# A change to a kernel

A Trainium2 kernel in raw Bass for eight cores. Each change is traced through the code before it is run; then its result is given, and at the end why.

## The inputs

From the reference program:

~~~python
D_MODEL = 2048
BATCH = 1
SEQ = 512
DEPTH = 1
CONV_CH = D_MODEL // 2
ATTN_WIDTH = D_MODEL - CONV_CH
HEAD_DIM = 128
N_HEADS = ATTN_WIDTH // HEAD_DIM
CONV_GROUPS = CONV_CH // HEAD_DIM
CONV_WIDTH = 31
DILATED_PATTERNS = ((128, 1), (512, 4), (2048, 16))
FFN_DIM = 5632
FFN_CONV_WIDTH = 3
IN_COLS = 2 * CONV_CH + 3 * ATTN_WIDTH
RMS_EPS = 1e-6
LN_EPS = 1e-5
NEG_BIG = -1e30
kernel_name = "hybrid_conformer_dilated_attn_encoder"
_drawn_inputs = setup_inputs
def setup_inputs(seed: int = 0) -> dict:
    key = jax.random.key(seed)
    ks = jax.random.split(key, 16)
    f32 = jnp.float32
    nrm = lambda k, shape, scale: jax.random.normal(k, shape, f32) * scale
    return {
        "x": nrm(ks[0], (BATCH, SEQ, D_MODEL), 1.0),
        "norm1_g": 1.0 + nrm(ks[1], (D_MODEL,), 0.02),
        "w_in": nrm(ks[2], (D_MODEL, IN_COLS), D_MODEL ** -0.5),
        "conv_dw_w": nrm(ks[3], (CONV_WIDTH, CONV_CH), CONV_WIDTH ** -0.5),
        "conv_dw_b": nrm(ks[4], (CONV_CH,), 0.01),
        "conv_ln_g": 1.0 + nrm(ks[5], (CONV_CH,), 0.02),
        "conv_ln_b": nrm(ks[6], (CONV_CH,), 0.01),
        "q_norm_g": 1.0 + nrm(ks[7], (HEAD_DIM,), 0.02),
        "k_norm_g": 1.0 + nrm(ks[8], (HEAD_DIM,), 0.02),
        "w_out": nrm(ks[9], (D_MODEL, D_MODEL), D_MODEL ** -0.5),
        "norm2_g": 1.0 + nrm(ks[10], (D_MODEL,), 0.02),
        "w_up": nrm(ks[11], (D_MODEL, 2 * FFN_DIM), D_MODEL ** -0.5),
        "ffn_dw_w": nrm(ks[12], (FFN_CONV_WIDTH, 2 * FFN_DIM), FFN_CONV_WIDTH ** -0.5),
        "ffn_dw_b": nrm(ks[13], (2 * FFN_DIM,), 0.01),
        "w_down": nrm(ks[14], (FFN_DIM, D_MODEL), FFN_DIM ** -0.5),
    }
def setup_inputs(seed=0):
    import zlib
    import numpy as np
    out = dict(_drawn_inputs(seed))
    spreads = {}
    factors = {'norm1_g': 4.828,
     'conv_dw_b': 21.359,
     'conv_ln_g': 16.969,
     'conv_ln_b': 33.968,
     'q_norm_g': 8.0,
     'k_norm_g': 8.0,
     'norm2_g': 4.09,
     'ffn_dw_b': 8.0}
    for name, (base, spread) in spreads.items():
        noise = np.random.default_rng([zlib.crc32(name.encode()), seed]).standard_normal(out[name].shape)
        drawn = base * np.exp(spread * noise) if base else spread * noise
        out[name] = __import__('jax').numpy.asarray(drawn.astype(out[name].dtype))
    for name, factor in factors.items():
        out[name] = (out[name] * factor).astype(out[name].dtype)
    return out
~~~

## The kernel

This version passes the check below. Parts that the changes do not touch are left out, as marked.

~~~python
from contextlib import ExitStack
import numpy as np
import concourse.bass as bass
from concourse import mybir
ALU = mybir.AluOpType
ACT = mybir.ActivationFunctionType
AXIS = mybir.AxisListType
F32 = mybir.dt.float32
F32R = mybir.dt.float32r
FLOAT_MAX = 3.0e38
CORES = 8
P = 128
S = 512
D = 2048
DT = D // P
ROWS = S // CORES
TAPS = 31
HALO = TAPS // 2 + 1
QROWS = ROWS + 2
GROWS = ROWS + 2 * HALO
Q0 = HALO - 1
KEYS = S // P
C = D // 2
CT = C // P
HEADS = 8
HB = 4
F = 5632
FT = F // P
KC = 4
NCOL = 512
HALF = KC // 2 * NCOL
GROUPS = F // NCOL
OUT_COLS = D // NCOL
RMS_EPS, LN_EPS = 1e-6, 1e-5
PATTERNS = ((128, 1), (512, 4), (2048, 16))
C_OUT = DT // KC * 5 * C // NCOL
C_FFN = C_OUT + DT // KC * OUT_COLS
LATE_DOWN = 3
def with_down(g):
    return 0 < g <= GROUPS - LATE_DOWN
def gate_chunk(g):
    return C_FFN if g == 0 else value_end(g - 1) + with_down(g - 1)
def value_end(g):
    return gate_chunk(g) + (2 * DT // KC + OUT_COLS - 1 if with_down(g) else 2 * DT // KC)
def down_end(g):
    if with_down(g + 1):
        return value_end(g + 1) + 1
    return value_end(GROUPS - 1) + OUT_COLS * (g - GROUPS + LATE_DOWN + 1)
CHUNKS = down_end(GROUPS - 1)
UNITS = 2 * CHUNKS
LEAD = 4
SPLITS = 5
WARM_UP = 7
FIRST = 8
BASE_SLOTS = 4
TOKEN_SLOTS = 6
P_G1 = 0
P_G2 = P_G1 + DT
P_CW = P_G2 + DT
P_CB = P_CW + CT * TAPS
P_LG = P_CB + CT
P_LB = P_LG + CT
P_QG = P_LB + CT
P_KG = P_QG + 1
P_FW = P_KG + 1
P_FB = P_FW + 2 * FT * 3
P_ALL = P_FB + 2 * FT
K_ID = 0
K_DIST = K_ID + P
K_LOGN = K_DIST + S
K_MEAN = K_LOGN + S
K_GMASK = K_MEAN + 1
K_QMASK = K_GMASK + 1
K_SUM = K_QMASK + 1
K_ALL = K_SUM + QROWS
SLOPES = [-2.0 ** (-8.0 * (h + 1) / HEADS) for h in range(HEADS)]
# ... lines 77 to 93 left out
        for kg in range(4):
            plan.append(("up_value", g, kg, GROUPS + g))
            if with_down(g):
                plan.append(("down", g - 1, g - 1, kg))
    for g in range(GROUPS - LATE_DOWN, GROUPS):
        plan += [("down", g, g, n) for n in range(OUT_COLS)]
    assert len(plan) == CHUNKS
    return plan
S_TOKENS = BASE_SLOTS
S_KEY_ROWS, S_KEY_HIGH, S_KEY_LOW, S_CONV, S_V_HIGH, S_V_LOW, S_MIX = range(
    S_TOKENS + TOKEN_SLOTS, S_TOKENS + TOKEN_SLOTS + 7)
SLOTS = S_MIX + 1
SLOT_ORDER = [0, 1, 2, 4, 5, S_V_HIGH, S_V_LOW, S_CONV, 3, S_KEY_ROWS, 6, 7, 8, 9, S_KEY_HIGH, S_KEY_LOW]
LATER_ORDER = SLOT_ORDER + [S_MIX]
RESIDUAL_AFTER = C_OUT + len(SLOT_ORDER)
def slot_plan():
    used, last, plan = [0] * SLOTS, {}, []
    for c in range(CHUNKS):
        if c < C_OUT:
            slot = c % BASE_SLOTS
        elif c < C_OUT + len(SLOT_ORDER):
            slot = SLOT_ORDER[c - C_OUT]
        else:
            slot = LATER_ORDER[(c - C_OUT - len(SLOT_ORDER)) % len(LATER_ORDER)]
        used[slot] += 1
        plan.append((slot, used[slot], last.get(slot)))
        last[slot] = c
    return plan
def hybrid_encoder_layer(nc, x_t, x_rows, w_in, w_out, w_up, w_down, params, consts, out):
    plan, slots = chunk_plan(), slot_plan()
    with ExitStack() as ctx:
        def sem(name):
            return ctx.enter_context(nc.semaphore(name))
        start = -(-nc.sbuf_base // 32) * 32
        def place(name, shape, dt, offset):
            size = 4 * int(np.prod(shape[1:]))
            assert offset % 32 == 0 and start + offset + size <= nc.sbuf_usable_end, (
                name, start + offset + size - nc.sbuf_usable_end)
            return nc.alloc_sbuf_tensor_at(name, shape, dt, offset=start + offset), -(-(offset + size) // 32) * 32
# ... lines 133 to 152 left out
        def place_slot(slot, offset):
            raw_slots[slot], end = place(f"w_raw{slot}", [P, KC * NCOL], F32, offset)
            return end
# ... lines 156 to 161 left out
        x_raw, _ = place("x_raw", [P, DT, S], F32, o)
# ... lines 163 to 168 left out
        x_sq, _ = place("x_squares", [P, DT, S], F32, r)
# ... lines 170 to 172 left out
        k_sq, _ = place("k_squares", [P, KEYS, NCOL], F32, r)
# ... lines 174 to 188 left out
        assert e <= o
        place_slot(S_V_HIGH, r)
        place_slot(S_V_LOW, r + slot_bytes)
        up_rows, e = place("up_rows", [P, 2, NCOL], F32, ffn_first)
        down_rows, _ = place("down_rows", [P, 2, NCOL], F32, ffn_first)
        up_conv, e = place("up_conv", [P, 2, KC * ROWS], F32, e)
        gate_act, e = place("gate_act", [P, KC * ROWS], F32, e)
        gated, e = place("gated", [P, KC * ROWS], F32, e)
        assert e <= ffn_first + slot_bytes
        hid, e = place("hidden_parts", [P, 2, KC, 2 * ROWS], F32R, ffn_second)
        up_mid, e = place("up_middle_tap", [P, 2, KC * ROWS], F32, e)
        square_out, e = place("square_out", [P, NCOL], F32, e)
        assert e <= ffn_second + slot_bytes
        last = place_slot(S_CONV, o)
        glu_t, o = place("glu_t", [P, CT, GROWS], F32, o)
        q_sq, _ = place("q_squares", [P, C], F32, o)
        conv_rows, o = place("conv_rows", [P, C], F32, o)
        conv, o = place("conv", [P, CT, QROWS], F32, o)
        assert last <= o
        q_rows, _ = place("q_rows", [P, C], F32, o)
        last = place_slot(S_MIX, o)
        mix_high, o = place("mix_high", [P, DT, QROWS], F32R, o)
        tap_prod, e = place("tap_products", [P, 2, KC, QROWS], F32, o)
        prod_sum, e = place("tap_product_sum", [P, KC, QROWS], F32, e + 4 * HB * QROWS)
        mix_low, o = place("mix_low", [P, DT, QROWS], F32R, o)
        assert e <= o and last <= o
        res, last = place("residual_rows", [P, D], F32, o)
        q_high, o = place("q_high", [P, HEADS, QROWS], F32R, o)
        q_low, o = place("q_low", [P, HEADS, QROWS], F32R, o)
        bias, o = place("bias", [P, S], F32, o)
        probs, o = place("probs", [P, 2, S], F32, o)
        assert last <= o
        acc = ctx.enter_context(nc.psum_tensor("acc", [P, 4, S], F32))
        turn = ctx.enter_context(nc.psum_tensor("turn", [P, 2, S], F32))
        side = ctx.enter_context(nc.psum_tensor("side", [P, 2, S], F32))
        score, attn_o = side[:, 0, :], side[:, 1, :]
        ident = con[:, K_ID:K_ID + P]
        def param(c):
            return par[:, c:c + 1]
        def raw(c):
            return raw_slots[slots[c][0]]
        def tokens(j):
            return x_first[:, j, :] if j < FIRST else x_raw[:, j, :]
        def v_tile(b, hh, blk):
            if b:
                return (t[:, hh, P * blk:P * (blk + 1)] for t in (late_high, late_low))
            return (t[:, blk, P * hh:P * (hh + 1)] for t in (v_high, v_low))
        def v_rows(b, part, blk):
            if b:
                return (late_high, late_low)[part][:, :, P * blk:P * (blk + 1)]
            return (v_high, v_low)[part][:, blk, :].rearrange("p (h n) -> p h n", n=P)
        def by_head(rows):
            return rows.rearrange("p (h n) -> p h n", n=P)
        def tiles(bank, width):
            return bank[:, 0:KC * width].rearrange("p (t n) -> p t n", n=width)
        def flat_tiles(t):
            return t.rearrange("p (t n) -> p t n", n=ROWS)
# ... lines 246 to 261 left out
        conv_turned, conv_rows_ready, centred, ln_squared, ln_ready, ln_turned, swish_done = (sem(n) for n in (
            "conv_turned", "conv_rows_ready", "centred", "ln_squared", "ln_ready", "ln_turned", "swish_done"))
        conv_high_ready, conv_low_ready = sem("conv_high_ready"), sem("conv_low_ready")
        q_rows_ready, q_squared, q_scaled, q_turned, q_high_ready, q_low_ready = (sem(n) for n in (
            "q_rows_ready", "q_squared", "q_scaled", "q_turned", "q_high_ready", "q_low_ready"))
# ... lines 267 to 269 left out
        bias_ready, score_made, max_ready, exp_done, sum_inverted, probs_ready = (sem(n) for n in (
            "bias_ready", "score_made", "max_ready", "exp_done", "sum_inverted", "probs_ready"))
        probs_turned, probs_high_ready, probs_low_ready = (sem(n) for n in (
            "probs_turned", "probs_high_ready", "probs_low_ready"))
        pv_done, heads_high_ready, heads_low_ready = sem("pv_done"), sem("heads_high_ready"), sem("heads_low_ready")
# ... lines 275 to 281 left out
        def arrivals(c):
            return 16 * slots[c][1]
        def splits_for(u):
            return u + 1 + min(u + 1, KC // 2)
        def unit_after(stage, i):
            return 2 * max(c for c in range(CHUNKS) if plan[c][0:2] == (stage, i)) + 2
        X_SPLIT = (None, None, None, None, 3, 3, 8, 9)
        X_SQUARE = {2: (0, 1), 8: (2,), 9: (3,)}
        SQUARED = (0, 1, 4, 5, 6, 2, 7, 3)
        X_ADD, X_STATS = {8: (1, 4), 9: (5, 6), 12: (2,), 14: (7, 3)}, 16
        ADDED = sum(X_ADD.values(), ())
        K_OUT = 17
        GLU_END = [unit_after("gate", j) for j in range(2)]
        GLU_TURN = [u + 1 for u in GLU_END]
        CONV = {30: 2, 31: 3, 36: 4, 37: 3, 46: 3, 47: 3,
                50: 4, 51: 2, 58: 1, 59: 3, 64: 2, 65: 1, 70: 1}
        Q_END = [unit_after("q", j) for j in range(2)]
        Q_NORM = [Q_END[0], Q_END[1] + 1]
        Q_TURN = [Q_END[0] + 2, Q_END[1] + 3]
        K_SQUARE, K_PREP, K_SCALE, K_TURN = (24, 72), (25, 72), (29, 73), ((31, 36), (74, 75))
        SCORE = [[64, 65, 66, 70], [75, 76, 77, 78]]
        PROBS = [[66, 68, 70, 72], [77, 78, 79, 82]]
        PV = [[73, 73, 74, 74], [81, 82, 84, 87]]
        LN_TURN, LN_BACK = (71, 72), 74
        X2_ADD = [2 * (C_OUT + 3 * OUT_COLS + n + 1) for n in range(OUT_COLS)]
        X2_TURN = [u + 2 for u in X2_ADD]
        UP_END = [(2 * gate_chunk(g) + 8, 2 * value_end(g)) for g in range(GROUPS)]
        UP_TURN = [(gate + 2, value + 2) for gate, value in UP_END]
        UP_TAPS = [[[turned + t // (part + 1) for t in range(KC)] for part, turned in enumerate(UP_TURN[g])]
                   for g in range(GROUPS)]
        UP_LAST_TAP = [[taps[-1] + 1 for taps in UP_TAPS[g]] for g in range(GROUPS)]
        GATE_ACT = [last[0] + 3 for last in UP_LAST_TAP]
        GATED = [last[1] for last in UP_LAST_TAP]
        HID_HIGH = [max(gated + 3, 2 * down_end(g - 2) if g >= 2 else 0) for g, gated in enumerate(GATED)]
        HID_LOW = [high + 1 for high in HID_HIGH]
        DOWN_END = [2 * (down_end(GROUPS - 2) + n + 1) for n in range(OUT_COLS - 1)]
        def token_scale(blk):
            return root[:, N_X, blk:blk + 1]
        block = ctx.enter_context(nc.Block())
        @block.sync
        def _(sp):
            def fetch(c):
# ... lines 324 to 340 left out
                if c == 0:
                    for half, arrived in enumerate((first_in, w_arrived[slot])):
                        cols = slice(HALF * half, HALF * (half + 1))
                        fetch_x(half)
                        sp.dma_start(raw(c)[:, cols], w[kg, n][:, cols]).then_inc(arrived, 16)
                elif c == CHUNKS - 1:
                    sp.dma_start(raw(c)[:, 0:HALF], w[kg, n][:, 0:HALF]).then_inc(last_in, 16)
# ... lines 348 to 350 left out
            def fetch_x(pair):
                at = slice(2 * pair, 2 * pair + 2)
                rows = x_first[:, at, :] if at.stop <= FIRST else x_raw[:, at, :]
                sp.dma_start(rows, x_t[:, at, :]).then_inc(x_in[pair], 16)
            sp.dma_start(par[:, 0:P_G2], params[:, 0:P_G2]).then_inc(gain_in, 16)
            fetch(0)
# ... lines 357 to 374 left out
        def _(act):
            count = {"prod": 0}
            def activate(*args, **kwargs):
                return nc.scalar.activation(*args, **kwargs)
            def split_high(u):
                if u >= UNITS:
                    return
                c, half = u // 2, u % 2
                if u == UNITS - 2:
                    act.wait_ge(last_in, 16)
                elif half == 0 or c == CHUNKS - 1:
                    act.wait_ge(w_arrived[slots[c][0]], arrivals(c))
                if u >= SPLITS:
                    act.wait_ge(unit_done, u - SPLITS + 1)
                activate(w_high[:, u % SPLITS, :], raw(c)[:, HALF * half:HALF * (half + 1)], ACT.Copy
                         ).then_inc(w_high_ready, 1)
            def x_high(pair):
                at = slice(2 * pair, 2 * pair + 2)
                act.wait_ge(x_in[pair], 16)
                for j in (2 * pair, 2 * pair + 1):
                    activate(h_high[:, j, :], tokens(j), ACT.Copy, scale=param(P_G1 + j)).then_inc(h_high_ready, 1)
                if 2 * pair >= FIRST:
                    activate(x_sq[:, at, :], x_raw[:, at, :], ACT.Square).then_inc(x_squared, 1)
            def x_square_first(pair):
                at = slice(2 * pair, 2 * pair + 2)
                activate(x_sq[:, at, :], x_first[:, at, :], ACT.Square).then_inc(x_squared, 1)
            def take_root(n, rows, width):
                act.wait_ge(mean_ready[n], 1)
                activate(std[0:rows, n, 0:width], mean_sq[0:rows, n, 0:width], ACT.Sqrt).then_inc(std_ready[n], 1)
            def head(b, hh):
                e = HB * b + hh
                p = probs[0:QROWS, e % 2, :]
                act.wait_ge(max_ready, e + 1)
                activate(p, p, ACT.Exp, bias=neg_max[0:QROWS, e % 2:e % 2 + 1], scale=-1.0,
                         accum_out=row_sum[0:QROWS, e % 2:e % 2 + 1]).then_inc(exp_done, 1)
                act.wait_ge(sum_inverted, e + 1)
                activate(p, p, ACT.Copy, scale=row_inv[0:QROWS, e % 2:e % 2 + 1]).then_inc(probs_ready, 1)
            def conv_products(amount):
                for _ in range(amount):
# ... lines 414 to 426 left out
            def attention(b, u):
                if u == K_SQUARE[b]:
                    act.wait_ge(k_rows_ready, KEYS * (b + 1))
                    if b:
                        act.wait_ge(score_made, HB)
                    activate(k_sq[:], k_rows[:], ACT.Square).then_inc(k_squared, 1)
                if u == K_PREP[b]:
                    take_root((N_K0, N_K1)[b], P, KEYS * HB)
                for hh in range(HB):
                    if u == K_TURN[b][hh // 2]:
                        act.wait_ge(k_turned, HB * b + hh + 1)
                        activate(k_high[:, hh, :], turn[:, hh % 2, :], ACT.Copy, scale=qk_gain[:, 0:1]
                                 ).then_inc(k_high_ready, 1)
                for hh in range(HB):
                    if u == PROBS[b][hh]:
                        act.wait_ge(probs_turned, HB * b + hh + 1)
                        if b and hh == 0:
                            act.wait_ge(pv_done, 1)
                        activate(probs_t_high[:, hh, :], turn[:, hh % 2, 0:KEYS * QROWS], ACT.Copy
                                 ).then_inc(probs_high_ready, 1)
                for hh in range(HB):
                    if u == SCORE[b][hh]:
                        head(b, hh)
                if u == PV[b][-1]:
                    act.wait_ge(pv_done, b + 1)
                    activate(mix_high[:, CT + HB * b:CT + HB * (b + 1), :], tiles(attn_o, QROWS), ACT.Copy
                             ).then_inc(heads_high_ready, 1)
            def up_out(g, part, u):
                act.wait_ge(unit_done, u)
                act.wait_ge(up_scale_ready, 1)
                if g:
                    act.wait_ge(up_turned, 2 * g - 1 + part)
                activate(up_rows[0:QROWS, part, :], side[0:QROWS, part, :], ACT.Copy,
                         scale=up_scale[0:QROWS, :]).then_inc(up_ready, 1)
            def up_first_taps(g, part, t):
                f, tile, at = FT * part + KC * g + t, slice(ROWS * t, ROWS * (t + 1)), QROWS * t
                if t == 0:
                    act.wait_ge(up_turned, 2 * g + part + 1)
                    if g:
                        act.wait_ge(hidden_ready, g)
                activate(up_conv[:, part, tile], turn[:, part, at:at + ROWS], ACT.Identity,
                         scale=param(P_FW + 3 * f), bias=param(P_FB + f))
                activate(up_mid[:, part, tile], turn[:, part, at + 1:at + 1 + ROWS], ACT.Copy,
                         scale=param(P_FW + 3 * f + 1)).then_inc(up_first, 1)
            def down_out(n):
                act.wait_ge(unit_done, 2 * (down_end(GROUPS - 2) + n + 1))
                if n >= 2:
                    act.wait_ge(down_summed, n - 1)
                activate(down_rows[:, n % 2, :], acc[:, n, :], ACT.Copy).then_inc(down_ready, 1)
            act.wait_ge(zeros_ready, 1)
            activate(std[:, 0, 0:1], bias[:, 0:1], ACT.Copy).then_inc(tables_ready, 1)
            act.wait_ge(gain_in, 16)
            for j in range(KC):
# ... lines 480 to 485 left out
                cols = slice(NCOL * (j % 2), NCOL * (j % 2 + 1))
                activate(w_high[:, j // 2, cols], raw(0)[:, NCOL * j:NCOL * (j + 1)], ACT.Copy).then_inc(w_high_ready, 1)
            x_high(2)
            x_high(3)
            for u in range(2, LEAD):
                split_high(u)
            for u in range(UNITS):
# ... lines 493 to 507 left out
                for j in range(2):
                    if u == GLU_END[j]:
                        act.wait_ge(unit_done, u)
                        if j:
                            act.wait_ge(glu_ready, j)
                        activate(gate_sig[0:GROWS, :], side[0:GROWS, 1, :], ACT.Sigmoid,
                                 scale=root[0:GROWS, N_X, 0:1]).then_inc(sig_ready, 1)
                    if u == GLU_TURN[j]:
                        act.wait_ge(glu_turned, j + 1)
                        activate(glu_t[:, KC * j:KC * (j + 1), :], tiles(turn[:, j, :], GROWS), ACT.Copy
                                 ).then_inc(glu_t_ready, 1)
                    if u == Q_END[j]:
                        act.wait_ge(unit_done, u)
                        activate(q_rows[0:QROWS, NCOL * j:NCOL * (j + 1)], side[0:QROWS, j, :], ACT.Copy,
                                 scale=root[0:QROWS, N_X, KEYS:KEYS + 1]).then_inc(q_rows_ready, 1)
                        act.wait_ge(q_rows_ready, j + 1)
                        activate(q_sq[0:QROWS, NCOL * j:NCOL * (j + 1)], q_rows[0:QROWS, NCOL * j:NCOL * (j + 1)],
                                 ACT.Square).then_inc(q_squared, 1)
                    if u == Q_NORM[j]:
                        take_root((N_Q0, N_Q1)[j], QROWS, HB)
                    if u == Q_TURN[j]:
                        act.wait_ge(q_turned, j + 1)
                        activate(q_high[:, HB * j:HB * (j + 1), :], tiles(turn[:, j, :], QROWS), ACT.Copy
                                 ).then_inc(q_high_ready, 1)
                for m in range(2):
                    if u == LN_TURN[m]:
                        act.wait_ge(conv_turned, m + 1)
                        activate(conv_rows[0:QROWS, NCOL * m:NCOL * (m + 1)], attn_o[0:QROWS, :], ACT.Copy,
                                 accum_out=ln_sum[0:QROWS, m:m + 1]).then_inc(conv_rows_ready, 1)
                for b in range(2):
                    attention(b, u)
                if u in CONV:
                    conv_products(CONV[u])
                for m in range(2):
                    half = slice(NCOL * m, NCOL * (m + 1))
                    if u == LN_TURN[1] + 1:
                        act.wait_ge(centred, 1)
                        if m:
                            act.wait_ge(ln_squared, m)
                        activate(conv[0:QROWS].rearrange("p t n -> p (t n)")[:, 0:NCOL], conv_rows[0:QROWS, half],
                                 ACT.Square, accum_out=ln_sq[0:QROWS, m:m + 1]).then_inc(ln_squared, 1)
                    if u == LN_BACK:
                        act.wait_ge(ln_turned, m + 1)
                        for t in range(KC):
                            activate(conv[:, KC * m + t, :], tiles((attn_o, score)[m], QROWS)[:, t, :], ACT.Silu,
                                     scale=param(P_LG + KC * m + t), bias=param(P_LB + KC * m + t)
                                     ).then_inc(swish_done, 1)
                        act.wait_ge(swish_done, KC * (m + 1))
                        activate(mix_high[:, KC * m:KC * (m + 1), :], conv[:, KC * m:KC * (m + 1), :], ACT.Copy
                                 ).then_inc(conv_high_ready, 1)
                if u == LN_TURN[1] + 1:
# ... lines 559 to 594 left out
                for g in range(GROUPS):
# ... lines 596 to 604 left out
                    if u == HID_HIGH[g]:
                        act.wait_ge(hidden_ready, g + 1)
                        if g >= 2:
                            act.wait_ge(unit_done, 2 * down_end(g - 2))
                        activate(hid[:, g % 2, :, 0:ROWS], flat_tiles(gated[:]), ACT.Copy).then_inc(hid_high_ready, 1)
            down_out(OUT_COLS - 1)
        @block.vector
        def _(dve):
            v = nc.vector
            count = {"newton": 0, "small": 0, "conv": 0}
            def newton_inc(ins):
                ins.then_inc(newton_step, 1)
                count["newton"] += 1
                return count["newton"]
            def small_inc(ins):
                ins.then_inc(small_step, 1)
                count["small"] += 1
                return count["small"]
            def split_low(u):
                if u >= UNITS:
                    return
                half = u % 2
                dve.wait_ge(w_high_ready, splits_for(u))
                v.tensor_tensor(w_low[:, u % SPLITS, :], raw(u // 2)[:, HALF * half:HALF * (half + 1)],
                                w_high[:, u % SPLITS, :].bitcast(F32), ALU.subtract).then_inc(w_low_ready, 1)
            def add_squares(pair):
                n = ADDED.index(pair)
                dve.wait_ge(x_squared, max(SQUARED.index(pair), SQUARED.index(0)) + 1)
                if n:
                    dve.wait_ge(x_added, n)
                v.tensor_tensor(x_sq[:, 0:2, :], x_sq[:, 0:2, :], x_sq[:, 2 * pair:2 * pair + 2, :], ALU.add
                                ).then_inc(x_added, 1)
            def x_low(j):
                dve.wait_ge(h_high_ready, j + 1)
                if j >= FIRST:
                    dve.wait_ge(x_squared, SQUARED.index(j // 2) + 1)
                v.scalar_tensor_tensor(out=h_low[:, j, :], in0=tokens(j), scalar=param(P_G1 + j),
                                       in1=h_high[:, j, :].bitcast(F32), op0=ALU.mult, op1=ALU.subtract
                                       ).then_inc(h_low_ready, 1)
            def finish_root(n, rows, width):
                r, step, mean = root[0:rows, n, 0:width], newton[0:rows, 0:width], mean_sq[0:rows, n, 0:width]
                dve.wait_ge(std_ready[n], 1)
                at = newton_inc(v.reciprocal(r, std[0:rows, n, 0:width]))
                dve.wait_ge(newton_step, at)
                at = newton_inc(v.tensor_tensor(step, r, r, ALU.mult))
                dve.wait_ge(newton_step, at)
                at = newton_inc(v.tensor_tensor(step, step, mean, ALU.mult))
                dve.wait_ge(newton_step, at)
                at = newton_inc(v.tensor_scalar(step, step, -0.5, 1.5, ALU.mult, ALU.add))
                dve.wait_ge(newton_step, at)
                v.tensor_tensor(r, r, step, ALU.mult).then_inc(root_ready[n], 1)
                dve.wait_ge(root_ready[n], 1)
            def mean_from(n, src, rows, width, scale, eps):
                v.tensor_scalar(mean_sq[0:rows, n, 0:width], src, scale, eps, ALU.mult, ALU.add).then_inc(mean_ready[n], 1)
            def head_means(n, squares, rows, width):
                at = small_inc(v.tensor_reduce(sums[0:rows, 0:width], squares, AXIS.X, ALU.add))
                dve.wait_ge(small_step, at)
                mean_from(n, sums[0:rows, 0:width], rows, width, 1.0 / P, RMS_EPS)
            def conv_taps(amount):
                for _ in range(amount):
# ... lines 665 to 690 left out
                    else:
                        dve.wait_ge(prod_used, made)
                        dve.wait_ge(tap_done, KC * (n + 1))
                        v.tensor_tensor(conv[:, half, :], conv[:, half, :], prod_sum[:], ALU.add).then_inc(conv_done, 1)
            def head_bias(e):
                v.scalar_tensor_tensor(out=bias[0:QROWS, :], in0=con[0:QROWS, K_DIST:K_DIST + S], scalar=SLOPES[e],
                                       in1=con[0:QROWS, K_LOGN:K_LOGN + S], op0=ALU.mult, op1=ALU.add
                                       ).then_inc(bias_ready, 1)
            def head(b, hh):
# ... lines 700 to 706 left out
                v.tensor_tensor_reduce(p, score[0:QROWS, :], bias[0:QROWS, :], -1.0, FLOAT_MAX, ALU.add, ALU.min,
                                       neg_max[0:QROWS, e % 2:e % 2 + 1]).then_inc(max_ready, 1)
                if e + 1 < HEADS:
                    dve.wait_ge(max_ready, e + 1)
                    head_bias(e + 1)
                dve.wait_ge(exp_done, e + 1)
                v.reciprocal(row_inv[0:QROWS, e % 2:e % 2 + 1], row_sum[0:QROWS, e % 2:e % 2 + 1]
                             ).then_inc(sum_inverted, 1)
            def attention(b, u):
                if u == K_PREP[b]:
                    dve.wait_ge(k_squared, b + 1)
                    head_means((N_K0, N_K1)[b], k_sq[:].rearrange("p b (h n) -> p (b h) n", n=P), P, KEYS * HB)
                if u == K_SCALE[b]:
                    n = (N_K0, N_K1)[b]
                    finish_root(n, P, KEYS * HB)
                    rows = k_rows[:].rearrange("p b (h n) -> p (b h) n", n=P)
                    v.tensor_tensor(rows, rows, root[:, n, :].unsqueeze(2).broadcast_to([P, KEYS * HB, P]), ALU.mult
                                    ).then_inc(k_scaled, 1)
                for hh in range(HB):
                    if u == K_TURN[b][hh // 2]:
                        dve.wait_ge(k_high_ready, HB * b + hh + 1)
                        v.scalar_tensor_tensor(out=k_low[:, hh, :], in0=turn[:, hh % 2, :], scalar=qk_gain[:, 0:1],
                                               in1=k_high[:, hh, :].bitcast(F32), op0=ALU.mult, op1=ALU.subtract
                                               ).then_inc(k_low_ready, 1)
                for hh in range(HB):
                    if u == PROBS[b][hh]:
                        dve.wait_ge(probs_high_ready, HB * b + hh + 1)
                        v.tensor_tensor(probs_t_low[:, hh, :], turn[:, hh % 2, 0:KEYS * QROWS],
                                        probs_t_high[:, hh, :].bitcast(F32), ALU.subtract).then_inc(probs_low_ready, 1)
                for hh in range(HB):
                    if u == SCORE[b][hh]:
                        head(b, hh)
                if u == PV[b][-1]:
                    dve.wait_ge(heads_high_ready, b + 1)
                    at = slice(CT + HB * b, CT + HB * (b + 1))
                    v.tensor_tensor(mix_low[:, at, :], tiles(attn_o, QROWS), mix_high[:, at, :].bitcast(F32),
                                    ALU.subtract).then_inc(heads_low_ready, 1)
            def up_taps(g, part):
                tap = 2 * g + part
                dve.wait_ge(up_first, KC * (tap + 1))
                for t in range(KC):
                    f = FT * part + KC * g + t
                    y = up_conv[:, part, ROWS * t:ROWS * (t + 1)]
                    v.scalar_tensor_tensor(out=y, in0=turn[:, part, QROWS * t + 2:QROWS * t + 2 + ROWS],
                                           scalar=param(P_FW + 3 * f + 2), in1=y, op0=ALU.mult, op1=ALU.add
                                           ).then_inc(up_tap, 1)
                dve.wait_ge(up_tap, KC * (tap + 1))
                v.tensor_tensor(up_conv[:, part, :], up_conv[:, part, :], up_mid[:, part, :], ALU.add
                                ).then_inc(up_summed, 1)
            v.memset(bias[:], 0.0).then_inc(zeros_ready, 1)
            dve.wait_ge(gain_in, 16)
            for j in range(KC):
# ... lines 759 to 763 left out
                v.tensor_tensor(w_low[:, j // 2, cols], raw(0)[:, NCOL * j:NCOL * (j + 1)],
                                w_high[:, j // 2, cols].bitcast(F32), ALU.subtract).then_inc(w_low_ready, 1)
            for j in range(4, 8):
                x_low(j)
            for u in range(2, LEAD):
                split_low(u)
            for u in range(UNITS):
# ... lines 771 to 794 left out
                for j in range(2):
                    if u == GLU_END[j]:
                        dve.wait_ge(sig_ready, j + 1)
                        if j:
                            dve.wait_ge(glu_turned, j)
                        v.scalar_tensor_tensor(out=glu_rows[0:GROWS, :], in0=side[0:GROWS, 0, :],
                                               scalar=glu_scale[0:GROWS, :], in1=gate_sig[0:GROWS, :],
                                               op0=ALU.mult, op1=ALU.mult).then_inc(glu_ready, 1)
                for j in range(2):
                    at = slice(HB * j, HB * (j + 1))
                    if u == Q_NORM[j]:
                        n, cols = (N_Q0, N_Q1)[j], slice(NCOL * j, NCOL * (j + 1))
                        dve.wait_ge(q_squared, j + 1)
                        head_means(n, q_sq[0:QROWS, cols].rearrange("p (h n) -> p h n", n=P), QROWS, HB)
                        finish_root(n, QROWS, HB)
                        rows = q_rows[0:QROWS, cols].rearrange("p (h n) -> p h n", n=P)
                        v.tensor_tensor(rows, rows, root[0:QROWS, n, 0:HB].unsqueeze(2).broadcast_to([QROWS, HB, P]),
                                        ALU.mult).then_inc(q_scaled, 1)
                        if j == 0:
                            head_bias(0)
                    if u == Q_TURN[j]:
                        dve.wait_ge(q_high_ready, j + 1)
                        v.tensor_tensor(q_low[:, at, :], tiles(turn[:, j, :], QROWS), q_high[:, at, :].bitcast(F32),
                                        ALU.subtract).then_inc(q_low_ready, 1)
                for b in range(2):
                    attention(b, u)
                if u in CONV:
                    conv_taps(CONV[u])
                if u == LN_TURN[1]:
                    dve.wait_ge(conv_rows_ready, 2)
                    at = small_inc(v.tensor_tensor(ln_mean[0:QROWS, :], ln_sum[0:QROWS, 0:1], ln_sum[0:QROWS, 1:2],
                                                   ALU.add))
                    dve.wait_ge(small_step, at)
                    at = small_inc(v.tensor_scalar(ln_mean[0:QROWS, :], ln_mean[0:QROWS, :], 1.0 / C, None, ALU.mult))
                    dve.wait_ge(small_step, at)
                    v.tensor_scalar(conv_rows[0:QROWS, :], conv_rows[0:QROWS, :], ln_mean[0:QROWS, :], None,
                                    ALU.subtract).then_inc(centred, 1)
                if u == LN_TURN[1] + 1:
# ... lines 833 to 890 left out
            for n in range(OUT_COLS):
                dve.wait_ge(down_summed, n + 1)
                cols = slice(NCOL * n, NCOL * (n + 1))
                v.tensor_tensor(res[0:QROWS, cols], res[0:QROWS, cols], turn[0:QROWS, n % 2, :] if n < 2 else
                                side[0:QROWS, n % 2, :], ALU.add).then_inc(out_ready, 1)
        @block.tensor
        def _(pe):
            mm = nc.tensor.matmul
            def multiply(u, bank, high, low, first, last):
                for j in range(KC // 2):
                    wh, wl = (w[:, u % SPLITS, NCOL * j:NCOL * (j + 1)] for w in (w_high, w_low))
                    mm(bank, high(j), wh, start=first and j == 0, stop=False)
                    mm(bank, high(j), wl, start=False, stop=False)
                    done = mm(bank, low(j), wh, start=False, stop=last and j == KC // 2 - 1)
                return done
            def turn_rows(bank, rows, cols):
                for t in range(KC):
                    last = nc.tensor.transpose(tiles(bank, rows.shape[0])[:, t, :], rows[:, cols + P * t:cols + P * (t + 1)],
                                               con[0:rows.shape[0], K_ID:K_ID + rows.shape[0]])
                return last
            def down_sum(n):
                pe.wait_ge(down_ready, n + 1)
                if n < 2:
                    pe.wait_ge(up_tap, KC * (2 * GROUPS - 1 + n))
                else:
                    pe.wait_ge(up_ready, 2 * GROUPS - 3 + n)
                dst = turn[0:QROWS, n % 2, :] if n < 2 else side[0:QROWS, n % 2, :]
                mm(dst, con[:, K_SUM:K_SUM + QROWS], down_rows[:, n % 2, :], start=True, stop=True
                   ).then_inc(down_summed, 1)
            def side_work(u):
                if u == X_STATS:
                    pe.wait_ge(const_in, 16)
                    pe.wait_ge(x_added, DT // 2)
                    for col, token in enumerate([P * blk for blk in range(KEYS)] + [Q0]):
                        last = mm(turn[:, 0, col:col + 1], x_sq[:, 0, token:token + P], con[:, K_MEAN:K_MEAN + 1],
                                  start=True, stop=True)
                    last.then_inc(stats_made, 1)
                for j in range(2):
                    if u == GLU_TURN[j]:
                        pe.wait_ge(glu_ready, j + 1)
                        if j == 0:
                            pe.wait_ge(mean_ready[N_X], 1)
                        else:
                            pe.wait_ge(k_low_ready, HB)
                        turn_rows(turn[:, j, :], glu_rows[0:GROWS, :], 0).then_inc(glu_turned, 1)
                for j in range(2):
                    if u == Q_TURN[j]:
                        pe.wait_ge(q_scaled, j + 1)
                        if j == 0:
                            pe.wait_ge(k_low_ready, HB)
                        else:
                            pe.wait_ge(probs_low_ready, HB)
                        turn_rows(turn[:, j, :], q_rows[0:QROWS, :], NCOL * j).then_inc(q_turned, 1)
                for b in range(2):
                    attention(b, u)
                for m in range(2):
                    if u == LN_TURN[m]:
                        pe.wait_ge(conv_done, m + 1)
                        if m == 0:
                            pe.wait_ge(q_rows_ready, 2)
                        else:
                            pe.wait_ge(conv_rows_ready, m)
                        for t in range(KC):
                            last = nc.tensor.transpose(attn_o[0:QROWS, P * t:P * (t + 1)], conv[:, KC * m + t, :], ident)
                        last.then_inc(conv_turned, 1)
                    if u == LN_BACK:
                        pe.wait_ge(ln_ready, 1)
                        if m:
                            pe.wait_ge(max_ready, HB)
                        else:
                            pe.wait_ge(heads_low_ready, 1)
                        turn_rows((attn_o, score)[m], conv_rows[0:QROWS, :], NCOL * m).then_inc(ln_turned, 1)
                if u in X2_TURN:
                    m = X2_TURN.index(u)
                    pe.wait_ge(x2_ready, m + 1)
                    if m < 2:
                        pe.wait_ge(probs_low_ready, 2 * HB - 1 + m)
                    else:
                        pe.wait_ge(h2_low_ready, KC * (m - 1))
                    turn_rows(turn[:, m % 2, :], res[0:QROWS, :], NCOL * m).then_inc(x2_turned, 1)
                for g in range(GROUPS):
                    for part in range(2):
                        if u == UP_TURN[g][part]:
# ... lines 974 to 976 left out
                            else:
                                pe.wait_ge(up_tap, KC * (2 * g - 1 + part))
                            turn_rows(turn[:, part, :], up_rows[0:QROWS, part, :], 0).then_inc(up_turned, 1)
            def attention(b, u):
                for hh in range(HB):
# ... lines 982 to 996 left out
                for hh in range(HB):
                    e = HB * b + hh
                    if u == PROBS[b][hh]:
# ... lines 1000 to 1006 left out
                        else:
                            pe.wait_ge(probs_low_ready, e - 1)
                        turn_rows(turn[:, hh % 2, :], probs[0:QROWS, e % 2, :], 0).then_inc(probs_turned, 1)
                for hh in range(HB):
                    e = HB * b + hh
                    if u == SCORE[b][hh]:
                        pe.wait_ge(k_low_ready, e + 1)
                        pe.wait_ge(q_low_ready, b + 1)
                        if e:
                            pe.wait_ge(max_ready, e)
                        if e == HB:
                            pe.wait_ge(swish_done, CT)
                        out_rows = score[0:QROWS, :]
                        mm(out_rows, q_high[:, e, :], k_high[:, hh, :], start=True, stop=False)
                        mm(out_rows, q_high[:, e, :], k_low[:, hh, :], start=False, stop=False)
                        mm(out_rows, q_low[:, e, :], k_high[:, hh, :], start=False, stop=True).then_inc(score_made, 1)
                for hh in range(HB):
                    if u == PV[b][hh]:
                        pe.wait_ge(probs_low_ready, HB * b + hh + 1)
                        if hh == 0:
                            pe.wait_ge(v_low_ready, KEYS * (b + 1))
                            if b:
                                pe.wait_ge(swish_done, KC)
                            else:
                                pe.wait_ge(conv_rows_ready, 2)
                        dst = tiles(attn_o, QROWS)[:, hh, :]
                        for blk in range(KEYS):
                            vh, vl = v_tile(b, hh, blk)
                            ph, pl = (t[:, hh, QROWS * blk:QROWS * (blk + 1)] for t in (probs_t_high, probs_t_low))
                            mm(dst, vh, ph, start=blk == 0, stop=False)
                            mm(dst, vh, pl, start=False, stop=False)
                            last = mm(dst, vl, ph, start=False, stop=blk == KEYS - 1)
                        if hh == HB - 1:
                            last.then_inc(pv_done, 1)
            pe.wait_ge(zeros_ready, 1)
            for _ in range(WARM_UP):
                mm(turn[:, 1, :], bias[:, 0:P], bias[:], start=True, stop=True)
            for u in range(UNITS):
                stage, i, kg, n = plan[u // 2]
# ... lines 1046 to 1086 left out
                elif stage in ("up_gate", "up_value"):
# ... lines 1088 to 1090 left out
                    if first:
                        if i:
                            pe.wait_ge(up_ready, 2 * i - 1 + part)
                        elif part == 0:
                            pe.wait_ge(max_ready, HEADS)
                        else:
                            pe.wait_ge(heads_low_ready, 2)
# ... lines 1098 to 1128 left out
    for col, at, rows in ((K_GMASK, first, GROWS), (K_QMASK, first + Q0, QROWS)):
# ... lines 1130 to 1132 left out
def channel_major(a):
    a = np.ascontiguousarray(a)
    a = a.reshape(1, -1) if a.ndim == 1 else a
    k, n = a.shape
    return a.reshape(k, n // P, P).transpose(2, 1, 0).reshape(P, -1)
def chunked(w):
    w = np.asarray(w)
    k, n = w.shape
    return np.ascontiguousarray(w.reshape(k // (KC * P), KC, P, n // NCOL, NCOL).transpose(0, 3, 2, 1, 4)).reshape(
        k // (KC * P), n // NCOL, P, KC * NCOL)
def kernel(x, norm1_g, w_in, conv_dw_w, conv_dw_b, conv_ln_g, conv_ln_b, q_norm_g, k_norm_g, w_out, norm2_g,
# ... lines 1144 to 1150 left out
    rows = np.asarray(x)[0]
    inputs = []
    for core in range(CORES):
# ... lines 1154 to 1161 left out
    args = [nc.dram_tensor(f"{n}_dram", a.shape, F32, kind="ExternalInput").ap() for n, a in inputs[0].items()]
    out = nc.dram_tensor("out_dram", (ROWS, D), F32, kind="ExternalOutput").ap()
# ... lines 1164 to 1168 left out
~~~

## The check

Each version is built for the chip and then run in the instruction-level simulator with its race detector on. The run must end, and the outputs must be finite and agree with the reference within bounds. A version can fail by a data race, a semaphore race, a deadlock, NaN or inf, wrong values, a read of memory that it has not written, or a refusal by the build. The simulator fills memory that was never written with NaN and refuses most reads of bytes that still belong to an earlier tile.

## Change 1, to the kernel above

~~~diff
--- before.py
+++ after.py
@@ -103,7 +103,7 @@
 S_KEY_ROWS, S_KEY_HIGH, S_KEY_LOW, S_CONV, S_V_HIGH, S_V_LOW, S_MIX = range(
     S_TOKENS + TOKEN_SLOTS, S_TOKENS + TOKEN_SLOTS + 7)
 SLOTS = S_MIX + 1
-SLOT_ORDER = [0, 1, 2, 4, 5, S_V_HIGH, S_V_LOW, S_CONV, 3, S_KEY_ROWS, 6, 7, 8, 9, S_KEY_HIGH, S_KEY_LOW]
+SLOT_ORDER = [0, 1, S_V_HIGH, S_V_LOW, 2, 4, 5, S_CONV, 3, S_KEY_ROWS, 6, 7, 8, 9, S_KEY_HIGH, S_KEY_LOW]
 LATER_ORDER = SLOT_ORDER + [S_MIX]
 RESIDUAL_AFTER = C_OUT + len(SLOT_ORDER)
 def slot_plan():
@@ -293,16 +293,16 @@
         K_OUT = 17
         GLU_END = [unit_after("gate", j) for j in range(2)]
         GLU_TURN = [u + 1 for u in GLU_END]
-        CONV = {30: 2, 31: 3, 36: 4, 37: 3, 46: 3, 47: 3,
-                50: 4, 51: 2, 58: 1, 59: 3, 64: 2, 65: 1, 70: 1}
+        CONV = {25: 2, 30: 2, 31: 3, 36: 4, 37: 3, 46: 1, 47: 3,
+                50: 4, 51: 3, 58: 1, 59: 4, 64: 1, 65: 1}
         Q_END = [unit_after("q", j) for j in range(2)]
         Q_NORM = [Q_END[0], Q_END[1] + 1]
         Q_TURN = [Q_END[0] + 2, Q_END[1] + 3]
         K_SQUARE, K_PREP, K_SCALE, K_TURN = (24, 72), (25, 72), (29, 73), ((31, 36), (74, 75))
-        SCORE = [[64, 65, 66, 70], [75, 76, 77, 78]]
-        PROBS = [[66, 68, 70, 72], [77, 78, 79, 82]]
-        PV = [[73, 73, 74, 74], [81, 82, 84, 87]]
-        LN_TURN, LN_BACK = (71, 72), 74
+        SCORE = [[61, 64, 65, 66], [75, 76, 77, 78]]
+        PROBS = [[64, 65, 66, 69], [77, 78, 79, 82]]
+        PV = [[71, 71, 71, 71], [81, 82, 84, 87]]
+        LN_TURN, LN_BACK = (70, 71), 73
         X2_ADD = [2 * (C_OUT + 3 * OUT_COLS + n + 1) for n in range(OUT_COLS)]
         X2_TURN = [u + 2 for u in X2_ADD]
         UP_END = [(2 * gate_chunk(g) + 8, 2 * value_end(g)) for g in range(GROUPS)]
@@ -532,7 +532,7 @@
                 for m in range(2):
                     if u == LN_TURN[m]:
                         act.wait_ge(conv_turned, m + 1)
-                        activate(conv_rows[0:QROWS, NCOL * m:NCOL * (m + 1)], attn_o[0:QROWS, :], ACT.Copy,
+                        activate(conv_rows[0:QROWS, NCOL * m:NCOL * (m + 1)], score[0:QROWS, :], ACT.Copy,
                                  accum_out=ln_sum[0:QROWS, m:m + 1]).then_inc(conv_rows_ready, 1)
                 for b in range(2):
                     attention(b, u)
@@ -947,11 +947,11 @@
                     if u == LN_TURN[m]:
                         pe.wait_ge(conv_done, m + 1)
                         if m == 0:
-                            pe.wait_ge(q_rows_ready, 2)
+                            pe.wait_ge(max_ready, HB)
                         else:
                             pe.wait_ge(conv_rows_ready, m)
                         for t in range(KC):
-                            last = nc.tensor.transpose(attn_o[0:QROWS, P * t:P * (t + 1)], conv[:, KC * m + t, :], ident)
+                            last = nc.tensor.transpose(score[0:QROWS, P * t:P * (t + 1)], conv[:, KC * m + t, :], ident)
                         last.then_inc(conv_turned, 1)
                     if u == LN_BACK:
                         pe.wait_ge(ln_ready, 1)
@@ -1028,7 +1028,7 @@
                             if b:
                                 pe.wait_ge(swish_done, KC)
                             else:
-                                pe.wait_ge(conv_rows_ready, 2)
+                                pe.wait_ge(q_rows_ready, 2)
                         dst = tiles(attn_o, QROWS)[:, hh, :]
                         for blk in range(KEYS):
                             vh, vl = v_tile(b, hh, blk)
~~~

### Trace

1. Hunks in the diff's order.
- `SLOT_ORDER`: `S_V_HIGH, S_V_LOW` move from positions 5, 6 to 2, 3. This alters the SBUF home of chunks 42 to 46 and hence of their fetches.
- `CONV`: a new entry at unit 25, changed amounts, and the entry at 70 removed.
- `SCORE[0]`, `PROBS[0]`, `PV[0]`, `LN_TURN`, `LN_BACK`: moved earlier. They touch `side` banks 0 (`score`) and 1 (`attn_o`), `turn`, `probs`, `conv_rows`, `mix_high` and `mix_low`.
- ACT `LN_TURN`: reads `score` instead of `attn_o`.
- PE `LN_TURN`: transposes into `score`; the m=0 wait becomes `max_ready, HB`.
- PE `PV`, b=0: the wait becomes `q_rows_ready, 2`.

2. Slots. `C_OUT` = 4·5·1024/512 = 40. Chunks 40 to 46 now use slots 0, 1, V_HIGH, V_LOW, 2, 4, 5. Slots 0 and 1 were last used by chunks 36 and 37. `v_tile` reads `v_high` only for b=0, so V_HIGH is free at `pv_done` 1, which PE makes at unit 71. Chunk 42 is multiplied from unit 84. The waits in `fetch` are partly left out, so its guard on this slot is not seen. `UNITS` and the length of 16 do not change.

3. Convolution amounts. Old: 2+3+4+3+3+3+4+2+1+3+2+1+1 = 32. New: 2+2+3+4+3+1+3+4+3+1+4+1+1 = 32. The running total after unit 37 is 14 (old 12), after 46 it is 15 in both, and after 47 it is 18 in both, so if each half takes 16 steps the second half still starts at 47. Unit 25 needs the first `glu_t`. With the first gate ending in chunk 11, `GLU_END[0]` = 24 and `GLU_TURN[0]` = 25, and ACT writes `glu_t` earlier in that unit than `conv_products`. `chunk_plan` is partly left out, so this placement is likely, not proven. The total reaches 32 at unit 65, before `LN_TURN[0]` = 70, so `conv_done` 2 can be met.

4. Where does q's second half end? PE at `Q_TURN[1]` runs `pe.wait_ge(probs_low_ready, HB)`. In the passing version the fourth probability turn is at unit 72, and `side_work` handles `Q_TURN` before `attention`. So `Q_TURN[1]` must be at least 73, or PE would wait on its own later work. `Q_TURN` = `[Q_END[0] + 2, Q_END[1] + 3]`, so `Q_END[1]` ≥ 70. The old `LN_TURN[0]` at 71 waited `q_rows_ready, 2`, which ACT makes at `Q_END[1]`; ACT at 71 itself waits for `conv_turned` 1, so `Q_END[1]` ≤ 71. It is even, hence 70; `Q_NORM[1]` = 71 and `Q_TURN[1]` = 73. None of these move with the diff.

5. Heads of b=0. Score 0 is at 61; at 64 come probs 0 and score 1, at 65 probs 1 and score 2, at 66 probs 2 and score 3, at 69 probs 3. Within a unit PE does `PROBS` before `SCORE`, and so do ACT and DVE. Score e waits `max_ready, e`. Probs 2 on `turn` bank 0 waits `probs_low_ready` 1, done at unit 64. No cycle appears in the printed lines. `Q_TURN[0]` must be at most 61; this rests on the hidden plan.

6. PSUM banks. Could the layer-norm transpose hit a bank still being read? `score` was last read by DVE's `tensor_tensor_reduce`, which increments `max_ready`; PE waits for 4. For m=1 PE waits `conv_rows_ready` 1, so ACT has finished reading bank 0. PV at 71 writes bank 1 after `q_rows_ready` 2, ACT's evacuation of that bank. `LN_BACK` m=1 writes `score` under `max_ready, HB`, too weak by itself, but PE has first waited `ln_ready`. `centred` waits `conv_rows_ready` 2, and the second square waits `centred`, so the printed part of the chain covers ACT's read; the link to `ln_ready` is left out.

7. SBUF overlays on ACT's new writes. `q_sq` and `conv_rows` share an offset. `LN_TURN[1]` at 71 writes `conv_rows` columns 512 to 1023, where q's second squares lie. DVE reads those squares in `head_means`, waits `small_step`, then increments `mean_ready`. ACT's `take_root` at `Q_NORM[1]` = 71 waits for that and precedes `LN_TURN` in the loop body. Ordered.

8. The next overlay: `q_rows, _ = place("q_rows", [P, C], F32, o)` does not advance `o`, and `mix_high, o = place("mix_high", [P, DT, QROWS], F32R, o)` begins at the same byte. `q_rows` covers bytes 0 to 4096, its second half 2048 to 4096. One `mix_high` tile is 66·4 = 264 bytes. The b=0 heads are tiles 8 to 11, bytes 2112 to 3168, all inside the second half of `q_rows`.

9. Does the b=0 copy into `mix_high` still come after `q_rows` is dead? ACT does it under `if u == PV[b][-1]`: formerly unit 74, now 71. It waits only `pv_done, 1`. `q_rows` half 1 is written by ACT at 70, scaled in place by DVE at 71 (`v.tensor_tensor(rows, rows, root...)`, increments `q_scaled`), and read by PE's `turn_rows(turn[:, j, :], q_rows[0:QROWS, :], NCOL * j)` at 73.

10. Formerly ACT at 73 ran `act.wait_ge(q_turned, j + 1)` with j=1, so the copy at 74 followed the transposes. Now ACT does the copy two units before that wait. Could another wait order it? ACT at 71 waits `mean_ready` (before the scaling), `conv_turned` 2 and `pv_done` 1. PE makes the last two in `side_work(71)`, before its `q_scaled` 2 wait at 73. None follows `q_scaled` or `q_turned`. In the other direction, `q_scaled` does not follow this ACT write. The Trainium skill's architecture page says engines run in parallel and synchronize only through semaphores. So ACT's write is unordered with DVE's scaling, and no wait puts it behind PE's read.

11. Remaining places. `mix_low` at 71 overlies the tap products, whose last use is at unit 65, and PE's conv transposes waited `conv_done`. `K_SQUARE[1]` = 72 waits `score_made` 4, made at 66. `LN_BACK` at 73 writes `mix_high` tiles 0 to 7 after ACT's `q_turned` 2 wait in the same unit, so that write is safe.

12. Weighing: the certain fault is the b=0 head copy into `mix_high` at unit 71 over live `q_rows` columns 512 onwards. It leaves DVE's scaling unordered with ACT's write, and it would also spoil q for heads 4 to 7. Wrong values would follow, but the race detector should meet the unordered accesses first. The unseen `fetch` and plan lines carry lesser risks. The forecast is a data race in SBUF.

Verdict before the run: it fails with a data race (chance of passing: 4 in 100).

### Result

The version failed with a data race.

~~~text
RaceCondition: Single-core race (core 0)
WRITE(mix_high_116) without proper synchronization with prior op WRITE(q_rows_114) which is DVE instruction #331, but this WRITE is only synchronized with DVE instructions through #325.
Prior Instruction I-2859 : DVE TensorTensor wait:S[root_ready3]>=1 out=[dt.float32@q_rows_114_set+512:[[1024, 66], [1, 512]]] in=[dt.float32@q_rows_114_set+512:[[1024, 66], [1, 512]], dt.float32@inverse_root_55_set+48:[[112, 66], [1, 4], [0, 128]]] op=AluOpType.mult  update:S[q_scaled]++1
Current Instruction I-1008 : ACT Activation wait:S[pv_done]>=1 out=[dt.float32r@mix_high_116_set+528:[[1056, 128], [1, 264]]] in=[dt.float32@side_set+512:[[1024, 128], [1, 264]], 0, 1, 0] func=ActivationFunctionType.Copy  update:S[heads_high_ready]++1
~~~

## Trying a fix

Steps 8 to 10 found this fault. The WRITE of `mix_high_116` at element 528, tile 8, is ACT I-1008 under `pv_done`; the prior WRITE at element 512 of `q_rows_114` is DVE #331, the scaling. ACT is ordered only through #325. The copy must follow `q_turned` 2.

~~~diff
--- before.py
+++ after.py
@@ -303,4 +303,5 @@
         PROBS = [[64, 65, 66, 69], [77, 78, 79, 82]]
         PV = [[71, 71, 71, 71], [81, 82, 84, 87]]
+        HEADS_OUT = [Q_TURN[1], PV[1][-1]]
         LN_TURN, LN_BACK = (70, 71), 73
         X2_ADD = [2 * (C_OUT + 3 * OUT_COLS + n + 1) for n in range(OUT_COLS)]
@@ -448,5 +449,5 @@
                     if u == SCORE[b][hh]:
                         head(b, hh)
-                if u == PV[b][-1]:
+                if u == HEADS_OUT[b]:
                     act.wait_ge(pv_done, b + 1)
                     activate(mix_high[:, CT + HB * b:CT + HB * (b + 1), :], tiles(attn_o, QROWS), ACT.Copy
@@ -737,5 +738,5 @@
                     if u == SCORE[b][hh]:
                         head(b, hh)
-                if u == PV[b][-1]:
+                if u == HEADS_OUT[b]:
                     dve.wait_ge(heads_high_ready, b + 1)
                     at = slice(CT + HB * b, CT + HB * (b + 1))
~~~

At unit 73 ACT waits `q_turned` 2 before `attention`, so the copy follows both the scaling and PE's read. PE's `LN_BACK` wait on `heads_low_ready` is met by ACT and DVE in the same unit, without a cycle, and `PV` stays at 71. The remaining risk is a second fault hidden by the first, likely around the left-out `fetch` guards for the reordered slots or the earlier heads. A pass is more likely than not. Chance of passing: 80 in 100.

The patched version passed the check.

The run confirms that the delayed copy closes the reported race and that no hidden fault stops the new schedule; the patched version was not run on a chip. The patch cures the fault. It gives up two units of the earlier copy: `attn_o` and the `mix_high` and `mix_low` heads of b=0 are handled at 73, while the heads' products stay at 71. The forecast's hidden risk rested on left-out `fetch` lines. No run tested the change's other hunks alone.

## Why change 1 failed

The rule is that where two buffers share bytes, the last use of those bytes in the old one on another engine needs a semaphore path to the first write of the same bytes in the new one. The path required here comes from the `place` offsets, and the architecture page supplies the rest: engines run in parallel and synchronize only through semaphores. Before the change the copy stood one unit behind ACT's `act.wait_ge(q_turned, j + 1)`, which follows PE's wait on `q_scaled`. Without that path, on a chip the copy may overwrite q before it is scaled or turned.

The trace in hindsight. Steps 8 to 10 decided it. Step 4's placing of the second q end rested on the passing version's waits, sound without the plan lines.

Step 11 is false where it says that `mix_low` at 71 overlies the tap products: tiles 8 to 11 take bytes 2112 to 3168 of `mix_low`, while `tap_prod` ends at byte 2112 and `prod_sum` starts at 3168, because `e + 4 * HB * QROWS` leaves that gap. Its finding that the write is safe still holds. Step 12 is false where it says that the copy would spoil q for heads 4 to 7: bytes 2112 to 3168 are columns 528 to 791 of `q_rows`, which belong to heads 4 and 5 and the start of head 6. Head 7 begins at column 896 and is untouched. Step 1 is incomplete: `LATER_ORDER` repeats the new order, so the chunks from 58 on that take the changed positions move too.

Steps 2, 3 and 5 leaned on left-out lines of `fetch`, `chunk_plan` and the convolution; step 6 left the link to `ln_ready` open. The pass of the patched version, which keeps the slots, the convolution amounts and the unit tables, settles for the simulator that they are acceptable. PE's read at the second q turn was not ordered ahead of the same copy either; the message does not name it, and the patched version orders both.

To carry over. When a schedule table moves a write earlier in a kernel that overlays buffers by hand, list the buffers sharing its bytes and check that the write still comes after their last uses: by a wait on that engine for each use on another engine, direct or through a chain of waits.
